# A change to a kernel

A Trainium2 kernel in Tile. Each change is traced through the code before it is run; then its result is given, and at the end why.

## The inputs

From the reference program:

~~~python
D_MODEL = 1024
BATCH = 1
SEQ = 1024
DEPTH = 1
DEC_BATCH = 1
DEC_SEQ = 64
PAST_LEN = 256
CHUNK = 64
SB_HEADS = 16
SB_HEAD_DIM = 64
SB_WIDTH = SB_HEADS * SB_HEAD_DIM
CONV_CH = D_MODEL
CONV_WIDTH = 31
MEM_TOKENS = 256
MEM_HEADS = 4
MEM_HEAD_DIM = D_MODEL // MEM_HEADS
MEM_WIDTH = MEM_HEADS * MEM_HEAD_DIM
N_BRANCH = 3
FFN_DIM = 2816
FFN_CONV_WIDTH = 3
Q_BLOCK = 128
NORM_EPS = 1e-6
IN_WIDTH = 3 * SB_WIDTH + 2 * CONV_CH + MEM_WIDTH + N_BRANCH * D_MODEL
kernel_name = 'stickbreak_conformer_memory_streaming_encoder'
_drawn_inputs = setup_inputs
def setup_inputs(seed: int = 0) -> dict:
    key = jax.random.key(seed)
    ks = iter(jax.random.split(key, 40))
    def nrm(shape, scale=1.0):
        return jax.random.normal(next(ks), shape, jnp.float32) * scale
    def gain(shape):
        return 1.0 + nrm(shape, 0.02)
    L = DEPTH
    return {
        'x_prompt': nrm((BATCH, SEQ, D_MODEL)),
        'x_sample': nrm((DEC_BATCH, DEC_SEQ, D_MODEL)),
        'mem_prompt': nrm((BATCH, MEM_TOKENS, D_MODEL)),
        'cache_sb_k': nrm((L, DEC_BATCH, SB_HEADS, PAST_LEN, SB_HEAD_DIM)),
        'cache_sb_v': nrm((L, DEC_BATCH, SB_HEADS, PAST_LEN, SB_HEAD_DIM)),
        'state_conv': nrm((L, DEC_BATCH, CONV_WIDTH - 1, CONV_CH), 0.5),
        'state_ffn_conv': nrm((L, DEC_BATCH, FFN_CONV_WIDTH - 1, 2 * FFN_DIM)),
        'cache_mem_k': nrm((L, DEC_BATCH, MEM_HEADS, MEM_TOKENS, MEM_HEAD_DIM)),
        'cache_mem_v': nrm((L, DEC_BATCH, MEM_HEADS, MEM_TOKENS, MEM_HEAD_DIM)),
        'g_mem': gain((L, D_MODEL)),
        'w_mem_kv': nrm((L, D_MODEL, 2 * MEM_WIDTH), D_MODEL ** -0.5),
        'g_mix_pre': gain((L, D_MODEL)),
        'g_mix_post': gain((L, D_MODEL)),
        'w_in': nrm((L, D_MODEL, IN_WIDTH), D_MODEL ** -0.5),
        'w_sb_o': nrm((L, SB_WIDTH, D_MODEL), SB_WIDTH ** -0.5),
        'conv_dw_w': nrm((L, CONV_WIDTH, CONV_CH), CONV_WIDTH ** -0.5),
        'conv_dw_b': nrm((L, CONV_CH), 0.02),
        'conv_ln_g': gain((L, CONV_CH)),
        'conv_ln_b': nrm((L, CONV_CH), 0.02),
        'w_conv_o': nrm((L, CONV_CH, D_MODEL), CONV_CH ** -0.5),
        'w_mem_o': nrm((L, MEM_WIDTH, D_MODEL), MEM_WIDTH ** -0.5),
        'w_out': nrm((L, D_MODEL, D_MODEL), D_MODEL ** -0.5),
        'g_ffn_pre': gain((L, D_MODEL)),
        'g_ffn_post': gain((L, D_MODEL)),
        'w_ffn_up': nrm((L, D_MODEL, 2 * FFN_DIM), D_MODEL ** -0.5),
        'ffn_dw_w': nrm((L, FFN_CONV_WIDTH, 2 * FFN_DIM), FFN_CONV_WIDTH ** -0.5),
        'w_ffn_down': nrm((L, FFN_DIM, D_MODEL), FFN_DIM ** -0.5),
    }
def setup_inputs(seed=0):
    import zlib
    import numpy as np
    out = dict(_drawn_inputs(seed))
    spreads = {}
    factors = {'g_mem': 8.071,
     'g_mix_post': 3.441,
     'conv_ln_g': 4.233,
     'conv_ln_b': 5.188,
     'g_ffn_pre': 2.871,
     'g_ffn_post': 17.99,
     'cache_sb_k': 3.071}
    for name, (base, spread) in spreads.items():
        noise = np.random.default_rng([zlib.crc32(name.encode()), seed]).standard_normal(out[name].shape)
        drawn = base * np.exp(spread * noise) if base else spread * noise
        out[name] = __import__('jax').numpy.asarray(drawn.astype(out[name].dtype))
    for name, factor in factors.items():
        out[name] = (out[name] * factor).astype(out[name].dtype)
    return out
~~~

## The kernel

This version passes the check below. Parts that the changes do not touch are left out, as marked.

~~~python
from contextlib import ExitStack
import concourse.bass as bass
import concourse.tile as tile
from concourse import mybir
from concourse.masks import make_identity, make_upper_triangular
from concourse._compat import with_exitstack
F32 = mybir.dt.float32
F32R = mybir.dt.float32r
BF16 = mybir.dt.bfloat16
AF = mybir.ActivationFunctionType
ALU = mybir.AluOpType
AX = mybir.AxisListType
PSUM = bass.MemoryType.PSUM
DRAM = bass.MemoryType.DRAM
P = 128
D = 1024
NK = D // P
TP = 1024
TS = 64
T = TP + TS
# ... lines 21 to 27 left out
NO = TP + 2 + TS
HW = 4 * 274
CH = ((0, 364), (364, 362), (726, 362))
# ... lines 31 to 44 left out
def encoder_step(ctx: ExitStack, tc: tile.TileContext, I, O):
    nc = tc.nc
    ACT, DVE, POOL, PE, SP = nc.scalar, nc.vector, nc.gpsimd, nc.tensor, nc.sync
    cp = ctx.enter_context(tc.tile_pool(name="cp", bufs=1))
    held = ctx.enter_context(ExitStack())
    wp = held.enter_context(tc.tile_pool(name="wp", bufs=2, reuse_waits="tile"))
    hp = held.enter_context(tc.tile_pool(name="hp", bufs=NK, reuse_waits="tile"))
    banks = ctx.enter_context(ExitStack())
    pp = banks.enter_context(tc.tile_pool(name="pp", bufs=2, space=PSUM))
    dp = ctx.enter_context(tc.tile_pool(name="dp", bufs=1, space=DRAM))
    def bank(tag, name):
        return pp.tile([P, 512], F32, tag=tag, name=name, bufs={"mm": 3, "av": 1}.get(tag, 2))
# ... lines 57 to 64 left out
    mean = cp.tile([P, P], F32, name="mean")
    POOL.memset(mean, 1.0 / D)
# ... lines 67 to 81 left out
    def split(hi, lo, src):
        ACT.copy(out=hi, in_=src)
        DVE.tensor_tensor(out=lo, in0=src, in1=hi.bitcast(F32), op=ALU.subtract)
    def split_scaled(hi, lo, src, col):
        ACT.activation(hi, src, AF.Copy, scale=col)
        DVE.scalar_tensor_tensor(
            out=lo, in0=src, scalar=col, in1=hi.bitcast(F32), op0=ALU.mult, op1=ALU.subtract
# ... lines 89 to 91 left out
    units = [(nm, i) for i in range(NK) for nm in ("cb", "ca", "qm", "ga", "gb")] + [("gc", i) for i in range(NK)]
    base = {"cb": CB, "ca": CA, "qm": CM, "ga": GA, "gb": GB, "gc": GC}
# ... lines 94 to 104 left out
            r = wp.tile([P, NK, P], F32, tag="wraw", name=f"wraw{i}", bufs=3)
# ... lines 106 to 114 left out
            hi = wp.tile([P, NK, P], F32R, tag="whi", name=f"whi{i}")
# ... lines 116 to 118 left out
    def next_w(ahead=2):
# ... lines 120 to 127 left out
        raws.pop(i, None)
        return ready.pop(i)
# ... lines 130 to 135 left out
    def dense_steps(r, chunks, evac, name, kouter=False, ahead=2, tags=("mm",) * 3, lag=0):
        w = next_w(ahead)
        if kouter:
            ps = [bank(tags[i], f"{name}_{i}") for i in range(len(chunks))]
            order = [(k + lag * (ci == 2), ci, k) for k in range(NK) for ci in range(len(chunks))]
            for _, ci, k in sorted(order):
                t0, n = chunks[ci]
                mms(ps[ci][:, :n], w, r, k, (slice(None), slice(t0, t0 + n)), k == 0, k == NK - 1)
                if k == NK - 1:
                    evac(ps[ci][:, :n], t0, n)
                yield k == NK - 1
            return
        for ci, (t0, n) in enumerate(chunks):
            ps = bank(tags[ci], f"{name}_{ci}")
            for k in range(NK):
                mms(ps[:, :n], w, r, k, (slice(None), slice(t0, t0 + n)), k == 0, k == NK - 1)
                if k == NK - 1:
                    evac(ps[:, :n], t0, n)
                yield k == NK - 1
    def dense(*args, **kw):
        for end in dense_steps(*args, **kw):
            if end:
                yield
    def run(g):
        for _ in g:
            pass
    def act_rows(name):
        hi = [hp.tile([P, HW], F32R, tag="ah", name=f"{name}h{k}")[:, :T] for k in range(NK)]
        lo = [hp.tile([P, HW], F32R, tag="al", name=f"{name}l{k}")[:, :T] for k in range(NK)]
        return hi, lo
    def rstd_of(ms, n, pool, name, tag="rstd", bufs=4):
        r = pool.tile([P, 1], F32, tag=tag, name=name, bufs=bufs)
        POOL.tensor_scalar(out=r[:n], in0=ms[:n], scalar1=EPS, scalar2=None, op0=ALU.add)
        POOL.tensor_tensor(out=r[:n], in0=r[:n], in1=mhalf[:n], op=ALU.pow)
        return r
    def segs(t0, n, gap):
        out = []
        if t0 < TP:
            m = min(n, TP - t0)
            out.append((0, m, t0))
        if t0 + n > TP:
            s = max(t0, TP)
            out.append((s - t0, t0 + n - s, s + gap))
        return out
    def layer_norm(t, tile_of):
# ... lines 181 to 190 stand in the diff
        PE.matmul(mu[:, :n], mean, s[:, :n], start=True, stop=True)
# ... lines 192 to 206 stand in the diff
        yield
        rs = bank("z", f"lrs{t}")
        PE.matmul(rs[:, :n], mean[:n, :], dg[:n, :n], start=True, stop=True)
# ... lines 210 to 217 stand in the diff
    with ExitStack() as st:
        ep = st.enter_context(tc.tile_pool(name="ep", bufs=1, reuse_waits="tile"))
        cw = ep.tile([P, 248], F32, name="cw")
        cst = ep.tile([P, NK * 30], F32, name="cst")
        grow = ep.tile([NK, P], F32, tag="cs", name="grow", bufs=2)
        SP.dma_start(out=grow, in_=I["g_mem"][0].rearrange("(r c) -> r c", c=P))
        def token_tile(src, n, name, tag):
            xt = ep.tile([P, D], F32, tag=tag, name=name, bufs={"qm": 4, "sg": 1}.get(tag, 2))
            SP.dma_start(out=xt[:n], in_=src)
            return xt
        def rstd_raw(xt, n, name, tag="rstd", bufs=4):
            junk = ep.tile([P, D], BF16, tag="junk", name=f"junk_{name}", bufs=1)
            ms = ep.tile([P, 1], F32, tag="ms", name=f"ms_{name}", bufs=4)
            ACT.activation(junk[:n], xt[:n], AF.Square, scale=1.0 / 32.0, accum_out=ms[:n])
            return rstd_of(ms, n, ep, f"rstd_{name}", tag, bufs)
        def norm(xt, n, name):
            r = rstd_raw(xt, n, name)
            DVE.tensor_scalar_mul(xt[:n], xt[:n], r[:n, 0:1])
        def turn(tiles, hi, lo, t0, gcol, name):
            n = sum(m for _, m in tiles)
            def piece(k):
                ps = bank("z" if k % 2 else "tr", f"{name}_{k}")
                o = 0
                for xt, m in tiles:
                    PE.transpose(ps[:, o : o + m], xt[:m, k * P : (k + 1) * P], ident[:m, :m])
                    o += m
                split_scaled(hi(k)[:, t0 : t0 + n], lo(k)[:, t0 : t0 + n], ps[:, :n], gcol[:, k : k + 1])
            return [lambda k=k: piece(k) for k in range(NK)]
        def x_tile(t):
            src = I["x_prompt"][0][t * P : (t + 1) * P, :] if t < 8 else I["x_sample"][0]
            return token_tile(src, rows_of(t), f"x{t}", XTAG[t])
        def vec_in(rows, n, c):
            ps = bank("tr", f"vecT{c}")
            PE.transpose(ps[:, :n], rows, ident[:n, :n])
            (DVE.tensor_copy if c == 0 else ACT.copy)(out=vec[:, c : c + n], in_=ps[:, :n])
        XTAG = ("qm",) * 4 + ("gt", "gt", "u", "u", "sg")
        hT = act_rows("h")
# ... lines 255 to 262 left out
        def vec_rows():
            rows = ep.tile([40, P], F32, tag="cs", name="vrows", bufs=2)
# ... lines 265 to 267 left out
        def x_group(ts):
            return [lambda t=t: norm(xts[t], rows_of(t), f"x{t}") for t in ts] + turn(
                [(xts[t], rows_of(t)) for t in ts], lambda k: hT[0][k], lambda k: hT[1][k], ts[0] * P, g_pre_c, f"xT{ts[0]}"
            )
        def small_inputs():
            r31 = ep.tile([124, 2, P], F32, tag="kf", name="r31", bufs=2)
            SP.dma_start(out=r31, in_=I["conv_dw_w"][0].rearrange("t (k c) -> (t k) c", c=P).rearrange("(a r) c -> r a c", r=124))
            r3 = ep.tile([66, 2, P], F32, tag="kf", name="r3", bufs=2)
            SP.dma_start(out=r3, in_=I["ffn_dw_w"][0].rearrange("t (k c) -> (t k) c", c=P).rearrange("(a r) c -> r a c", r=66))
            rst = ep.tile([30, D], F32, tag="acc", name="rst", bufs=2)
            SP.dma_start(out=rst, in_=I["state_conv"][0, 0])
            rfs = ep.tile([88, P], F32, tag="cs", name="rfs", bufs=2)
# ... lines 280 to 300 left out
        with tc.manual_schedule(engines={mybir.EngineType.Activation}):
# ... lines 302 to 306 left out
        def mem_kv(kv):
            acc = [bank(tag, f"mkv{kv}_{i}") for i, tag in enumerate(("mm", "mm", "mm", "av"))]
            for k in range(NK):
                wh, wl = (w.rearrange("p k c -> p (k c)") for w in next_w())
                for i, ps in enumerate(acc):
# ... lines 312 to 316 left out
                if k < NK - 1:
                    yield
            stage = []
            for a in range(2):
                st = ep.tile([P, D], F32, tag="ost", name=f"mst{kv}{a}", bufs=2)
                ACT.activation(st[:, 0:512], acc[2 * a], AF.Copy, scale=rmem[a][:, 0:1])
                DVE.tensor_scalar_mul(st[:, 512:D], acc[2 * a + 1], rmem[a][:, 0:1])
# ... lines 324 to 329 left out
            yield
# ... lines 331 to 344 left out
        bg = []
        owed = [0.0]
        def drain(n):
            owed[0] += n
            while owed[0] >= 1 and bg:
                bg.pop(0)()
                owed[0] -= 1
            owed[0] = min(owed[0], 1.0)
        def conv_ops(i, u):
            acc = ep.tile([P, 1118], F32, tag="acc", name=f"acc{i}", bufs=2)
            def first():
                ACT.activation(acc, u[:, 0:1118], AF.Identity, bias=cb_c[:, i : i + 1], scale=cw[:, i : i + 1])
            def tap(t):
                DVE.scalar_tensor_tensor(
                    out=acc, in0=u[:, t : t + 1118], scalar=cw[:, t * 8 + i : t * 8 + i + 1], in1=acc,
                    op0=ALU.mult, op1=ALU.add,
                )
            def last():
                SP.dma_start(out=d_cc[i * P : (i + 1) * P, 0:TP], in_=acc[:, 0:TP])
                SP.dma_start(out=d_cc[i * P : (i + 1) * P, TP:T], in_=acc[:, 1054:1118])
            return [first] + [lambda t=t: tap(t) for t in range(1, 31)] + [last]
        def conv_state(i, u):
            tp = bank("tr", f"cs{i}")
            PE.transpose(tp[:30, 0:P], u[:, 1024:1054], ident)
            PE.transpose(tp[:30, P : 2 * P], u[:, 1118:1148], ident)
            cs = ep.tile([30, 2 * P], F32, tag="cs", name=f"cso{i}", bufs=2)
            ACT.copy(out=cs, in_=tp[:30, : 2 * P])
            SP.dma_start(out=O["conv_state_prompt"][0, 0][:, i * P : (i + 1) * P], in_=cs[:, 0:P])
            SP.dma_start(out=O["conv_state_sample"][0, 0][:, i * P : (i + 1) * P], in_=cs[:, P : 2 * P])
        def mem_attention(h, qh, ql):
            ost = [ep.tile([P, T], F32, tag="ost", name=f"ost{h}{j}", bufs=2) for j in range(2)]
            kr = ep.tile([P, 2, 256], F32, tag="mst", name=f"ckr{h}", bufs=2)
# ... lines 377 to 379 left out
            ckh = ep.tile([P, 2, 256], F32R, tag="ck", name=f"ckh{h}", bufs=2)
            ckl = ep.tile([P, 2, 256], F32R, tag="ck", name=f"ckl{h}", bufs=2)
# ... lines 382 to 386 left out
            yield
# ... lines 388 to 394 left out
            def softmax(sc, n, m, pt, name):
                mx = ep.tile([P, 2], F32, tag="mx", name=f"mx{name}", bufs=4)
                sm = ep.tile([P, 2], F32, tag="sm", name=f"sm{name}", bufs=4)
                DVE.tensor_reduce(
                    out=mx[:n, :m], in_=sc[:n, : 256 * m].rearrange("p (a b) -> p a b", b=256), op=ALU.max, axis=AX.X
                )
                DVE.tensor_scalar_mul(mx[:n, :m], mx[:n, :m], -1.0 / 16.0)
                for a in range(m):
                    ACT.activation(
                        pt[:n, a, :], sc[:n, a * 256 : (a + 1) * 256], AF.Exp, bias=mx[:n, a : a + 1],
                        scale=1.0 / 16.0, accum_out=sm[:n, a : a + 1],
                    )
                DVE.reciprocal(sm[:n, :m], sm[:n, :m])
                for a in range(m):
                    DVE.tensor_scalar_mul(pt[:n, a, :], pt[:n, a, :], sm[:n, a : a + 1])
            for g in range(2):
                pt = ep.tile([P, 4, 256], F32, tag="b", name=f"mp{h}{g}", bufs=4)
                for b in range(2):
                    sc = bank("z", f"msc{h}{g}{b}")
                    for a in range(2):
                        scores(sc[:, a * 256 : (a + 1) * 256], 4 * g + 2 * b + a, mkh[h], mkl[h])
                    softmax(sc, P, 2, pt[:, 2 * b : 2 * b + 2, :], f"{h}{g}{b}")
                    yield
                yield
                ph = ep.tile([P, 2, 512], F32R, tag="b", name=f"mph{h}{g}", bufs=4)
                pl = ep.tile([P, 2, 512], F32R, tag="b", name=f"mpl{h}{g}", bufs=4)
                for a in range(2):
                    tp = bank("tr", f"mpT{h}{g}{a}")
                    for t in range(4):
                        PE.transpose(tp[:, t * P : (t + 1) * P], pt[:, t, a * P : (a + 1) * P], ident)
                    split(ph[:, a, :], pl[:, a, :], tp)
                yield
                for j in range(2):
                    o = bank("z", f"mo{h}{g}{j}")
                    c = slice(h * 256 + j * P, h * 256 + (j + 1) * P)
                    for a in range(2):
                        PE.matmul(o, mvh[a][:, c], ph[:, a, :], start=a == 0, stop=False)
                        PE.matmul(o, mvh[a][:, c], pl[:, a, :], start=False, stop=False)
                        PE.matmul(o, mvl[a][:, c], ph[:, a, :], start=False, stop=a == 1)
                    ACT.copy(out=ost[j][:, g * 512 : (g + 1) * 512], in_=o)
                yield
            sc = bank("z", f"msc{h}s")
# ... lines 437 to 447 stand in the diff
                    PE.matmul(
                        o[:, j * TS : (j + 1) * TS], vr[:, a, j * P : (j + 1) * P], pf[:, a * TS : (a + 1) * TS],
                        start=a == 0, stop=a == 1,
                    )
            for j in range(2):
                ACT.copy(out=ost[j][:, TP:T], in_=o[:, j * TS : (j + 1) * TS])
                SP.dma_start(out=d_om[(2 * h + j) * P : (2 * h + j + 1) * P, :], in_=ost[j])
            yield
        mem_gens = []
        def step_mem(n=1):
            for _ in range(n):
                while mem_gens:
                    try:
                        next(mem_gens[0])
# ... lines 462 to 473 stand in the diff
        def conv_b(i):
            sg = ep.tile([P, T], F32, tag="sg", name=f"sg{i}", bufs=1)
            u = ep.tile([P, 1148], F32, tag="u", name=f"u{i}", bufs=2)
            us[i] = (sg, u)
            def evac(ps, t0, n):
                ACT.activation(sg[:, t0 : t0 + n], ps, AF.Sigmoid)
            yield from dense(hT, CH, evac, f"cb{i}")
        def conv_a(i):
            sg, u = us[i]
            def evac(ps, t0, n):
                for o, m, c in segs(t0, n, 60):
                    c0 = c + 30 if c < TP else c
                    DVE.tensor_tensor(
                        out=u[:, c0 : c0 + m], in0=ps[:, o : o + m], in1=sg[:, t0 + o : t0 + o + m], op=ALU.mult
                    )
            yield from dense(hT, CH, evac, f"ca{i}")
        def start_conv(i):
            drain(len(bg))
            _, u = us.pop(i)
            POOL.memset(u[:, 0:30], 0.0)
            POOL.tensor_copy(out=u[:, 1054:1084], in_=cst[:, i * 30 : (i + 1) * 30])
            bg.extend(conv_ops(i, u))
            conv_state(i, u)
        def mem_q(i):
            qmh[i] = ep.tile([P, T], F32R, tag="qm", name=f"qmh{i}", bufs=4)
            qml[i] = ep.tile([P, T], F32R, tag="qm", name=f"qml{i}", bufs=4)
            def evac(ps, t0, n):
                split(qmh[i][:, t0 : t0 + n], qml[i][:, t0 : t0 + n], ps)
            yield from dense(hT, CH, evac, f"qm{i}")
        def pace(g, ops):
            for _ in g:
                drain(ops)
                step_mem()
        todo = [None] * 3
        vrows = []
        slab = 0
        for kv in range(2):
            for _ in mem_kv(kv):
                slab += 1
                if slab == 6:
                    rmem += [rstd_raw(mt[i], P, f"mem{i}", "rmem", 2) for i in range(2)]
                if slab < NT:
                    xts.append(x_tile(slab))
                if slab == 1:
                    vrows.append(vec_rows())
                if slab == 2:
                    vec_in(vrows[0], 40, NK)
                if slab in (4, 8, 9):
                    todo += x_group({4: (0, 1, 2, 3), 8: (4, 5, 6, 7), 9: (8,)}[slab])
                if slab == 8:
                    todo += [lambda h=h: key_turn(h) for h in range(4)]
                if slab == 10:
                    todo.append(small_inputs)
                for _ in range(4):
                    if todo and (f := todo.pop(0)):
                        f()
# ... lines 530 to 540 stand in the diff
            elif nm == "ca":
                pace(conv_a(i), 2.2)
                start_conv(i)
            elif nm == "qm":
                pace(mem_q(i), 2.2)
# ... lines 546 to 565 stand in the diff
            step_mem()
        while live:
            g = live.pop(0)
            if next(g, 0) is None:
# ... lines 570 to 577 stand in the diff
        kept = []
        def project(p, S):
            waiting = []
            def free():
                return p < 2 or all(u.over for u in weave.units[p - 2])
            def keep_q():
                if "qd" not in S:
                    for nm in ("qd", "ql"):
                        S[nm] = [ap.tile([P, T], F32R, tag=nm, name=f"{nm}{p}{i}", bufs=4) for i in range(2)]
                for ps, t0, n in waiting:
                    c = slice(t0, t0 + n)
                    split(S["qd"][0][:, c], S["ql"][0][:, c], ps)
                    weave.work((n, n))
                waiting.clear()
            for end in dense_steps(hT, QCH, lambda *a: waiting.append(a), f"q{p}"):
                if waiting and free():
                    keep_q()
                yield end
            if waiting:
                weave.until(free)
                keep_q()
            for q in (S["qd"], S["ql"]):
                for d, s, e in ((1, 64, 64), (1, 0, 64), (0, 64, 0)):
                    SP.dma_start(out=q[d][s : s + 64, :].bitcast(F32), in_=q[0][e : e + 64, :].bitcast(F32))
            vpast = ap.tile([P, 2, P], F32, tag="vpr", name=f"vpr{p}", bufs=2)
            def load_past(dst, src):
                for i in range(2):
                    SP.dma_start(
                        out=dst[:, :, 64 * i : 64 * i + 64], in_=src[0, 0, 2 * p + i].rearrange("(a p) d -> p a d", p=P)
                    )
            load_past(vpast, I["cache_sb_v"])
            S["vpast"] = vpast
            def token_major(ps, t0, n, nm, out_p, out_s, after=None, guard=None):
                weave.until(lambda: len(kept) < 2)
                kept.append((nm, t0))
                f = ap.tile([P, 384], F32, tag="kvf", name=f"{nm}f{p}_{t0}", bufs=2)
                ACT.copy(out=f[:, :n], in_=ps)
                done = weave.work((n, 0))
                def turn():
                    kept.remove((nm, t0))
                    tp = bank("tr", f"{nm}T{p}_{t0}")
# ... lines 619 to 624 left out
                    sg = ap.tile([P, 384], F32, tag="kvs", name=f"{nm}s{p}_{t0}", bufs=2)
                    ACT.copy(out=sg[:, : m * P], in_=tp[:, : m * P])
                    if after:
                        after(tp, m)
                    for i in range(2):
                        SP.dma_start(
                            out=out_p[0, 0, 2 * p + i, t0 : t0 + m * P].rearrange("(a p) d -> p a d", p=P),
                            in_=sg[:, : m * P].rearrange("p (a c) -> p a c", c=P)[:, :, 64 * i : 64 * i + 64],
                        )
                    if rest:
                        sn = sg[P - rest :, m * P : m * P + P]
                        ACT.copy(out=sn, in_=tp[P - rest :, m * P : m * P + P])
                        if nm == "v":
                            DVE.tensor_copy(out=S["vn"][P - rest :, :], in_=sn)
                        for i in range(2):
                            SP.dma_start(out=out_s[0, 0, 2 * p + i], in_=sn[:, 64 * i : 64 * i + 64])
                weave.late(turn, done, n, after is not None, guard)
# ... lines 642 to 646 left out
            def k_split(dst, ps, c):
                n = c.stop - c.start
                hi = ap.tile([P, 384], F32R, tag="kh", name=f"kh{p}_{n}_{c.start}", bufs=2)
# ... lines 650 to 663 left out
            yield from dense_steps(hT, QCH, evac_k, f"k{p}")
# ... lines 665 to 679 left out
            yield from dense_steps(hT, QCH, evac_v, f"v{p}", kouter=p == NK - 1, lag=3)
        def stick(rows, groups, n, be, r):
            for zt, c0, m in groups:
                ACT.activation(be[:rows, c0 : c0 + m], zt[:rows, :m], AF.Sigmoid, scale=0.125)
                ACT.activation(r[:rows, c0 : c0 + m], zt[:rows, :m], AF.Sigmoid, scale=-0.125)
        def sticks(rows, n, be, r):
            rv = r[:rows, 0:n][:, ::-1]
            DVE.tensor_tensor_scan(out=rv, data0=rv, data1=rv, initial=1.0, op0=ALU.mult, op1=ALU.min)
            DVE.tensor_tensor(out=be[:rows, 0 : n - 1], in0=be[:rows, 0 : n - 1], in1=r[:rows, 1:n], op=ALU.mult)
        def unit(p, S, i, c):
            hr = slice(64 * i, 64 * i + 64)
            qd, ql, ks = S["qd"][i], S["ql"][i], S["ks"][i]
            bes, scores, rest = [], [], []
            def score(tb, gi, k0, m, cell):
                q = slice(tb * P, (tb + 1) * P)
                n = P * (tb + 1)
                if gi == 0:
                    if tb < 4:
                        be = ap.tile([P, 512], F32, tag="bes", name=f"be{p}{i}{tb}", bufs=4)
                        cell.append(ap.tile([P, 512], F32, tag="rs", name=f"r{p}{i}{tb}", bufs=2))
# ... lines 700 to 702 left out
                    bes.append(be)
                z = bank("z", f"z{p}{i}{tb}_{k0}")
                kk = slice(k0, k0 + m)
                PE.matmul(z[:, :m], qd[:, q], ks[:, kk], start=True, stop=False)
                dg = k0 <= tb * P < k0 + m
                PE.matmul(z[:, :m], ql[:, q], ks[:, kk], start=False, stop=not dg)
                if dg:
                    o = tb * P - k0
                    PE.matmul(z[:, o : o + P], identb, maskb, start=False, stop=True)
                be, r = bes[-1], cell[0]
# ... lines 713 to 722 left out
            acc = []
            def turn(b):
# ... lines 725 to 727 left out
                if b < c:
                    for a in range(2):
                        for e in range(2):
                            o = a * 256 + e * P
                            PE.transpose(tp[:, o : o + P], bes[e][:, (2 * b + a) * P : (2 * b + a + 1) * P], ident)
                    split(hi, lo, tp)
                    order = ((2 * b, 0, 0), (2 * b + 1, 0, 256))
                else:
                    PE.transpose(tp[:, 0:P], bes[1][:, (2 * c + 1) * P : (2 * c + 2) * P], ident)
                    for e in range(2):
                        PE.transpose(tp[:, (1 + e) * P : (2 + e) * P], bes[e][:, 2 * c * P : (2 * c + 1) * P], ident)
                    split(hi[:, 0:384], lo[:, 0:384], tp[:, 0:384])
                    order = ((2 * c, 0, P), (2 * c + 1, P, 0))
                split_of[b] = (hi, lo, order)
            def values(b):
                if b == 0:
                    acc.append(bank("av", f"av{p}{i}{c}"))
                av = acc[0]
                hi, lo, order = split_of.pop(b)
                for j, t0, o in order:
# ... lines 748 to 750 left out
                if b == c:
# ... lines 752 to 754 left out
                    os_ = ap.tile([P, 256], F32, tag="os", name=f"os{p}{i}{c}", bufs=2)
                    DVE.tensor_tensor(out=os_[hr, :], in0=av[hr, :256], in1=tmp[hr, :], op=ALU.add)
# ... lines 757 to 759 left out
        def sample_unit(p, S, i):
# ... lines 761 to 764 left out
            def scores():
# ... lines 766 to 771 left out
                be = ap.tile([P, 512], F32, tag="bes", name=f"bes{p}{i}", bufs=4)
                r = ap.tile([P, 512], F32, tag="rs", name=f"rs{p}{i}", bufs=2)
# ... lines 774 to 776 left out
            def turn():
# ... lines 778 to 781 left out
                sf = ap.tile([P, 3 * TS], F32, tag="sf", name=f"sf{p}{i}", bufs=1)
                ACT.copy(
                    out=sf.rearrange("p (a t) -> p a t", a=3),
                    in_=tp[:, : 3 * P].rearrange("p (a t) -> p a t", a=3)[:, :, P - TS :],
                )
                cell.append(sf)
            def values():
                sf = cell[1]
                av = bank("av", f"avs{p}{i}")
                for a in range(2):
                    PE.matmul(av[:, :TS], S["vpast"][:, a, :], sf[:, a * TS : (a + 1) * TS], start=a == 0, stop=False)
                PE.matmul(av[:, :TS], S["vn"], sf[:, 2 * TS :], start=False, stop=True)
                os_ = ap.tile([P, 256], F32, tag="os", name=f"oss{p}{i}", bufs=2)
# ... lines 795 to 801 left out
        class Line:
# ... lines 803 to 816 left out
            def end(self):
                return self.busy[-1][1] if self.busy else 0.0
        class Weave:
# ... lines 820 to 834 left out
            def work(self, sizes, at=None):
                at = (self.now if at is None else at) + self.HOP
# ... lines 837 to 841 left out
            def add(self, units):
# ... lines 843 to 847 left out
            def value(self, force):
# ... lines 849 to 851 left out
                self.vq.pop(0)
# ... lines 853 to 858 left out
            def later(self, force):
# ... lines 860 to 864 left out
                self.lq.pop(0)
# ... lines 866 to 871 left out
            def turn(self, force):
# ... lines 873 to 875 left out
                self.tq.pop(0)
# ... lines 877 to 881 left out
                g, long = u.values.pop(0)
# ... lines 883 to 886 left out
            def score(self, force):
# ... lines 888 to 890 left out
                behind = max(self.act.end, self.dve.end) - self.now > self.BACK
                if not force and (self.zq_ready > self.now or self.z_free[-2] > self.now or self.r_free[-2] > self.now or behind):
                    return 0.0
                self.zq.pop(0)
# ... lines 895 to 903 left out
                    done = self.dve.put(done, self.dve_time(scan))
                    self.r_free.append(done)
                    u.ready = max(u.ready, done + 0.15)
                if last:
                    self.tq += [(u, g, k, i == 0, i == len(u.turns) - 1) for i, (g, k) in enumerate(u.turns)]
                return took
            def take(self, force=False):
                for queue, piece in ((self.vq, self.value), (self.lq, self.later), (self.tq, self.turn), (self.zq, self.score)):
                    if queue and (took := piece(force)):
                        self.now += took
                        return took
                return 0.0
            def left(self):
                return self.zq or self.tq or self.vq or self.lq
            def mix(self, steps):
                for i, _ in enumerate(steps):
                    if i % (3 * NK) == 0:
                        self.work((1024, 1024))
                    self.now += self.STEP
                    while self.left() and self.take():
                        pass
            def until(self, cond):
                n = 0
                while not cond():
                    if not self.take():
                        self.now += 0.1
                        n += 1
                        if n > 60:
                            self.take(force=True)
                            n = 0
            def finish(self):
                self.until(lambda: not self.left())
        weave = Weave()
        def attend(p, S):
            units = []
            for i in range(2):
# ... lines 940 to 961 stand in the diff
                yield
            while live:
                g = live.pop(0)
                if next(g, 0) is None:
                    live.append(g)
        S = {}
        weave.mix(beside_norms(project(0, S)))
        for p in range(NK - 1):
            attend(p, S)
            S = {}
            weave.mix(project(p + 1, S))
        attend(NK - 1, S)
        mem_ops = act_rows("om")
        def mem_row(k):
            raw = ap.tile([P, T], F32, tag="qd", name=f"omr{k}", bufs=4)
            SP.dma_start(out=raw, in_=d_om[k * P : (k + 1) * P, :])
            split(mem_ops[0][k], mem_ops[1][k], raw)
        for k in range(5):
            mem_row(k)
        for _ in range(8):
            if not weave.take():
                weave.now += 0.46
        def silu_row(k):
            raw = ap.tile([P, T], F32, tag="qd", name=f"cvr{k}", bufs=4)
            SP.dma_start(out=raw, in_=d_silu[k * P : (k + 1) * P, :])
            return raw
        def mem_out(m):
            gt = ap.tile([P, T], F32, tag="ks", name=f"mgt{m}", bufs=4)
            SP.dma_start(out=gt, in_=d_gate[2][m * P : (m + 1) * P, :])
            def evac(ps, t0, n):
                DVE.tensor_tensor(out=gt[:, t0 : t0 + n], in0=ps, in1=gt[:, t0 : t0 + n], op=ALU.mult)
            late_rows = list(range(5, NK)) if m == 0 else []
            for i, end in enumerate(dense_steps(mem_ops, CH, evac, f"mo{m}", kouter=m in (0, NK - 1))):
                if late_rows and i % 3 == 0:
                    mem_row(late_rows.pop(0))
                yield end
# ... lines 998 to 1007 left out
    NG = 274
    RW = 2 + 4 * NG
    right = ctx.enter_context(ExitStack())
    op = right.enter_context(tc.tile_pool(name="op", bufs=1, side="right", reuse_waits="tile"))
# ... lines 1012 to 1019 left out
    def project_out(j, ops, name, before, after):
        for m in range(NK):
# ... lines 1022 to 1025 left out
            def evac(ps, t0, n):
                g = gt[:, t0 : t0 + n]
                DVE.tensor_tensor(out=g, in0=ps, in1=g, op=ALU.mult)
                mg = merged[:, m, t0 : t0 + n]
                DVE.tensor_tensor(out=mg, in0=mg, in1=g, op=ALU.add)
            last = name == "sb" and m == NK - 1
            run(dense(
                ops, CH, evac, f"{name}{m}", kouter=m in (0, NK - 1) and not last,
# ... lines 1034 to 1039 left out
    X, ws = [None, None], []
# ... lines 1041 to 1043 left out
    def sub(out, a, b):
        DVE.tensor_tensor(out=out, in0=a, in1=b, op=ALU.subtract)
    y_tiles = tuple(range(NT))
    ow = ctx.enter_context(ExitStack())
    opw = ow.enter_context(tc.tile_pool(name="opw", bufs=1, reuse_waits="tile"))
# ... lines 1049 to 1051 left out
        raw = wp.tile([P, D], F32, tag="wraw", name=f"wor{k}", bufs=3)
# ... lines 1053 to 1064 left out
    def turn_bank(name):
        return bank("tr", name) if ff is None else ff.tile([P, 2, 512], F32, tag="ff", name=name, bufs=4)[:, 0, :]
    def turn_some(dt, gap=0.6, rest=1.2):
        now[0] += dt
        if turns and turns[0][0] <= now[0] and turned[0] + gap <= now[0]:
            turns.pop(0)[1]()
            turned[0] = now[0]
        if others and othered[0] + rest <= now[0]:
            others.pop(0)()
            othered[0] = now[0]
    def residual(t):
        xt = wp.tile([P, D], F32, tag="wraw", name=f"xr{t}", bufs=3)
# ... lines 1077 to 1082 left out
        hi = wp.tile([P, NK, P], F32R, tag="whi", name=f"mgh{t}")
# ... lines 1084 to 1091 left out
    def finish(t, xt, ys):
# ... lines 1093 to 1096 left out
        if t == 8:
            ysum = op.tile([P, T], F32, tag="row", name="ysum", bufs=4)[:, :D]
            for e in range(2):
                c = slice(e * 512, e * 512 + 512)
                ACT.copy(out=ysum[:n, c], in_=ys[e][TS : 2 * TS, :])
                DVE.tensor_tensor(out=ysum[:n, c], in0=ysum[:n, c], in1=ys[e][:n, :], op=ALU.add)
# ... lines 1103 to 1105 left out
        POOL.tensor_tensor(out=ms[:n, 0:1], in0=ms[:n, 0:1], in1=ms[:n, 1:2], op=ALU.add)
        r = rstd_of(ms[:, 0:1], n, op, f"or{t}")
        for e in range(2):
            c = slice(e * 512, e * 512 + 512)
            DVE.scalar_tensor_tensor(out=tt[:n, c], in0=yv[e], scalar=r[:n, 0:1], in1=gpost[:n, c], op0=ALU.mult, op1=ALU.mult)
        DVE.tensor_tensor(out=xt[:n], in0=xt[:n], in1=tt[:n], op=ALU.add)
# ... lines 1112 to 1115 left out
        DVE.tensor_scalar_mul(tt[:n], xt[:n], r2[:n, 0:1])
        return tt, n
    def turn_group(group, wait, then):
        t0 = group[0][0]
        c0 = 2 + (t0 * P if t0 < 8 else TP + 2)
        w = sum(m for _, _, m in group)
        def piece(k):
            ps = turn_bank(f"h2T{t0}_{k}")
            o = 0
            for _, xx, m in group:
# ... lines 1126 to 1133 left out
    def tiles_a():
        X[0] = x_tiles(
# ... lines 1136 to 1138 left out
    def sums(g, j0, j1):
        if g == 0 and X[0] is None:
# ... lines 1141 to 1143 left out
        def form(j, src):
            return lambda: split(*(x[:, :, j0:j1] for x in X[g][j]), src)
# ... lines 1146 to 1166 left out
    def w_tile(pool, tag, name, bufs=None):
# ... lines 1168 to 1172 left out
    for oi, t in enumerate(y_tiles):
# ... lines 1174 to 1178 left out
        elif oi + 1 == NT - 1:
            xts[y_tiles[oi + 1]] = residual(y_tiles[oi + 1])
        elif oi + 2 == NT - 1:
            gate_w.append(wp.tile([P, NK, P], F32, tag="wraw", name="gw0", bufs=3))
            value_w.append(op.tile([P, NK, P], F32, name="vw0"))
            w_load(0)
        ys = [bank("mm" if oi % 2 else "z", f"y{t}_{e}") for e in range(2)]
# ... lines 1186 to 1194 left out
        tt, n = finish(t, xts.pop(t), ys)
        group.append((t, tt, n))
        if t not in (0, 2, 5):
            then = THEN.get(group[0][0])
# ... lines 1199 to 1202 left out
    ff = banks.enter_context(tc.tile_pool(name="ff", bufs=4, space=PSUM, reuse_waits="tile"))
    bp = held.enter_context(tc.tile_pool(name="bp", bufs=1, reuse_waits="tile"))
    wf = [wp.tile([P, NK, P], F32R, tag=("whi", "wlo")[j % 2], name=f"wf{j}") for j in range(4)]
    wf.append(w_tile(op, "row", "wf4", 4).bitcast(F32R))
    wf.append(wp.tile([P, NK, P], F32, tag="wraw", name="wf5", bufs=3).bitcast(F32R))
    wf.append(w_tile(op, "row", "wf6", 4).bitcast(F32R))
    gate_w.append(wp.tile([P, NK, P], F32, tag="wraw", name="gw1", bufs=3))
# ... lines 1210 to 1213 left out
    def w_form(f, j):
# ... lines 1215 to 1219 left out
        if j == 1:
            DVE.tensor_tensor(out=s1, in0=w21, in1=w22, op=ALU.add)
            sub(s2, s1, w11)
        elif j == 2:
            sub(s3, w11, w21)
        elif j == 4:
# ... lines 1226 to 1230 left out
    def product(f, j, gs, steps=None):
        both = ff.tile([P, 2, 512], F32, tag="ff", name=f"ff{f}_{j}{gs[0]}", bufs=4)
        w = wf[j]
        for i, g in enumerate(gs):
            xh, xl = X[g][j]
            ps = both[:, i, :NG]
            for k in range(4):
# ... lines 1238 to 1240 left out
                if steps:
                    steps(0.4)
# ... lines 1243 to 1246 left out
        def add(out, a):
            DVE.tensor_tensor(out=out, in0=a, in1=ps, op=ALU.add)
# ... lines 1249 to 1251 left out
        elif j == P6:
            add(g2, g1)
        elif j == P7:
            add(v1, g2)
        elif j == P5:
            add(g2, g2)
            add(v2, v1)
        elif j == P3:
            add(g2, g2)
        elif j == P2:
            add(g1, g1)
        else:
            add(v1, v1)
    fl = flast.rearrange("p (r f) -> p f r", r=4)
    def conv(f, half):
        raw, m = mf[:, 2 * half + f % 2, :], half * NF + f
        acc = mf[:, 4 + (2 * f + half) % 3, 0:NO]
# ... lines 1269 to 1271 left out
        ACT.activation(acc, raw[:, 0:NO], AF.Copy, scale=fw[:, m : m + 1])
        for t in (1, 2):
            DVE.scalar_tensor_tensor(
                out=acc, in0=raw[:, t : NO + t], scalar=fw[:, t * 44 + m : t * 44 + m + 1], in1=acc,
                op0=ALU.mult, op1=ALU.add,
            )
        return acc
    accs = {}
    def after(f, j):
        if j == 0:
            accs[f] = conv(f, 0)
        elif j == 1:
            ACT.activation(accs[f], accs[f], AF.Gelu_apprx_tanh)
            accs[f, "v"] = conv(f, 1)
        elif j == 3:
            ga, va = accs.pop(f), accs.pop((f, "v"))
            DVE.tensor_tensor(out=ga, in0=ga, in1=va, op=ALU.mult)
# ... lines 1289 to 1292 left out
    X[1] = x_tiles(lambda j, e: bp.tile([P, 4, NG], F32R, name=f"xb{j}{e}"))
    for j in range(7):
        product(0, j, (0,), lambda dt: turn_some(dt, 0.7, 0.4))
    while turns or others:
# ... lines 1297 to 1312 left out
    yp = ctx.enter_context(tc.tile_pool(name="yp", bufs=8, space=PSUM, reuse_waits="tile"))
    gp = ctx.enter_context(tc.tile_pool(name="gp", bufs=1, reuse_waits="tile"))
# ... lines 1315 to 1323 left out
    def g_load(f0, nf, t0, nt):
        hi, lo = (gp.tile([P, GC], F32R, tag=f"g{e}", name=f"g{f0}_{t0}{e}", bufs=2) for e in "hl")
        n = nt * nf
        raw = gp.tile([P, GC], F32, tag="gr", name=f"g{f0}_{t0}r", bufs=2)[:, :n]
# ... lines 1328 to 1338 left out
    def down(y, f, g, i, c, e):
# ... lines 1340 to 1343 left out
        PE.matmul(y, gh[:, i, c], wl[:, HALF[e]], start=False, stop=last and gl is None)
        if gl is not None:
# ... lines 1346 to 1350 left out
    def close_half(t, y, e, o, ms):
        n = rows_of(t)
        c = HALF[e]
        if t == 8:
            ACT.copy(out=o[:n, c], in_=y[TS : 2 * TS, :])
            DVE.tensor_tensor(out=o[:n, c], in0=o[:n, c], in1=y[:n, :], op=ALU.add)
            y = o[:, c]
        ACT.activation(junk[:n], y[:n], AF.Square, scale=1.0 / 32.0, accum_out=ms[:n, e : e + 1])
        DVE.tensor_tensor(out=o[:n, c], in0=y[:n], in1=gpo[:n, c], op=ALU.mult)
    def close(t, o, ms):
        n = rows_of(t)
        r = gp.tile([P, 1], F32, tag="rstd", name=f"fr{t}", bufs=4)
        POOL.tensor_scalar(out=r[:n], in0=ms[:n, 1:2], scalar1=ms[:n, 0:1], scalar2=EPS, op0=ALU.add, op1=ALU.add)
        POOL.tensor_tensor(out=r[:n], in0=r[:n], in1=mhalf[:n], op=ALU.pow)
        dst = O["y_prompt"][0][t * P : (t + 1) * P, :] if t < 8 else O["y_sample"][0]
        x1 = x1s.pop(t)
        for c in HALF if t == 7 else (slice(0, D),):
            DVE.scalar_tensor_tensor(out=o[:n, c], in0=o[:n, c], scalar=r[:n, 0:1], in1=x1[:n, c], op0=ALU.mult, op1=ALU.add)
            SP.dma_start(out=dst[:, c], in_=o[:n, c])
    def y_banks(t):
        return [yp.tile([P, 512], F32, tag="y", name=f"dn{t}_{e}", bufs=8) for e in range(2)]
# ... lines 1372 to 1382 left out
    for f in range(NF):
# ... lines 1384 to 1390 left out
        if f == 5:
# ... lines 1392 to 1399 left out
            late = ctx.enter_context(tc.tile_pool(name="late", bufs=1, reuse_waits="tile"))
            gpo = late.tile([P, D], F32, name="gfpost")
            junk = late.tile([P, 512], BF16, name="junk")
# ... lines 1403 to 1423 left out
    for t in rest:
# ... lines 1425 to 1427 left out
        for f0, nf in CHUNK:
            i += 1
            load_chunk(i)
            g = loaded.pop((t, f0))
# ... lines 1432 to 1457 left out
def kernel(**inputs):
# ... lines 1459 to 1463 left out
    for name in _INS:
        a = np.ascontiguousarray(inputs[name])
        arrays[f"in_{name}"] = a
        ins[name] = nc.dram_tensor(f"in_{name}", a.shape, mybir.dt.from_np(a.dtype), kind="ExternalInput").ap()
    for name, shape in _OUTS:
        outs[name] = nc.dram_tensor(f"out_{name}", shape, F32, kind="ExternalOutput").ap()
# ... lines 1470 to 1472 left out
    return tuple(r.results[0][f"out_{name}"] for name, _ in _OUTS)
~~~

## The check

Each version is built for the chip and then run in the instruction-level simulator with its race detector on. The run must end, and the outputs must be finite and agree with the reference within bounds. A version can fail by a data race, a semaphore race, a deadlock, NaN or inf, wrong values, a read of memory that it has not written, or a refusal by the build. The simulator fills memory that was never written with NaN and refuses most reads of bytes that still belong to an earlier tile. Tile gives a tile its slot at its first write; tiles of one tag take their slots in the order in which the code first writes them, while other ready work may be reordered; a deadlock over slots is found when the kernel is built. The race detector takes semaphore waits and drains, with what follows from them, as order. Queue order serves between TensorE's matmuls and transposes, except in the row-tile case below; on another engine it does not order a compute instruction's write after an earlier compute instruction's read, whatever the distance. It also counts as data races, when nothing orders them, two engines on one PSUM bank and 32-partition quadrant, reads included; two matmuls from different row tiles of one tiling mode into one bank and quadrant; and two Pool instructions in which different Q7 cores both read or both write the same 16 partitions, the cores being counted from each operand's start partition. A wait on an engine's compute instruction covers its earlier compute instructions. Most reads of SBUF or PSUM bytes last written under another tensor's name are refused, padding included.

## Change 1, to the kernel above

~~~diff
--- before.py
+++ after.py
@@ -181,10 +181,12 @@
         n = rows_of(t)
         cols = slice(t * P, t * P + n)
         def big(kind):
-            return tile_of(kind, [P, NK * P], f"l{kind}{t}").rearrange("p (k t) -> p k t", k=NK)[:, :, :n]
+            return tile_of(kind, [P, NK * n], f"l{kind}{t}", t).rearrange("p (k t) -> p k t", k=NK)
         ct = big("c")
         SP.dma_start(out=ct, in_=d_cc[:, cols].rearrange("(k p) t -> p k t", p=P))
-        s = tile_of("s", [P, P], f"ls{t}")
+        yield
+        small = tile_of("s", [P, 3 * P], f"ls{t}", t)
+        s, v, dg = (small[:, P * i : P * i + P] for i in range(3))
         DVE.tensor_reduce(out=s[:, :n], in_=ct.rearrange("p k t -> p t k"), op=ALU.add, axis=AX.X)
         yield
         mu = bank("z", f"lmu{t}")
@@ -192,15 +194,13 @@
         DVE.tensor_tensor(out=ct, in0=ct, in1=mu[:, :n].unsqueeze(1).to_broadcast([P, NK, n]), op=ALU.subtract)
         sq = big("q")
         ACT.activation(sq, ct, AF.Square)
-        s = tile_of("v", [P, P], f"lv{t}")
-        DVE.tensor_reduce(out=s[:, :n], in_=sq.rearrange("p k t -> p t k"), op=ALU.add, axis=AX.X)
+        DVE.tensor_reduce(out=v[:, :n], in_=sq.rearrange("p k t -> p t k"), op=ALU.add, axis=AX.X)
         yield
         var = bank("av", f"lvar{t}")
-        PE.matmul(var[:n, 0:1], s[:, :n], mean[:, 0:1], start=True, stop=True)
+        PE.matmul(var[:n, 0:1], v[:, :n], mean[:, 0:1], start=True, stop=True)
         vr = lnr[:n, t : t + 1]
         ACT.activation(vr, var[:n, 0:1], AF.Identity, bias=epsc[:n, 0:1])
         POOL.tensor_tensor(out=vr, in0=vr, in1=mhalf[:n], op=ALU.pow)
-        dg = tile_of("d", [P, P], f"ld{t}")
         DVE.tensor_scalar(
             out=dg[:n, :n], in0=ident[:n, :n], scalar1=vr, scalar2=float(D), op0=ALU.mult, op1=ALU.mult
         )
@@ -210,8 +210,9 @@
         DVE.tensor_tensor(out=ct, in0=ct, in1=rs[:, :n].unsqueeze(1).to_broadcast([P, NK, n]), op=ALU.mult)
         for k in range(NK):
             ACT.activation(ct[:, k, :], ct[:, k, :], AF.Identity, bias=lb_c[:, k : k + 1], scale=lg_c[:, k : k + 1])
-        ACT.activation(sq, ct, AF.Sigmoid)
-        DVE.tensor_tensor(out=ct, in0=ct, in1=sq, op=ALU.mult)
+        sg = big("q")
+        ACT.activation(sg, ct, AF.Sigmoid)
+        DVE.tensor_tensor(out=ct, in0=ct, in1=sg, op=ALU.mult)
         SP.dma_start(out=d_silu[:, cols].rearrange("(k p) t -> p k t", p=P), in_=ct)
         yield
     norms = list(range(NT))
@@ -437,11 +438,13 @@
             scores(sc[:TS, :256], 8, ckh, ckl)
             pt = ep.tile([TS, 1, 256], F32, tag="pts", name=f"mp{h}s", bufs=1)
             softmax(sc, TS, 1, pt, f"{h}s")
+            yield
             tp = bank("tr", f"mpT{h}s")
             for a in range(2):
                 PE.transpose(tp[:, a * TS : (a + 1) * TS], pt[:, 0, a * P : (a + 1) * P], ident[:TS, :TS])
             pf = ep.tile([P, 2 * TS], F32, tag="cs", name=f"mpf{h}", bufs=2)
             ACT.copy(out=pf, in_=tp[:, : 2 * TS])
+            yield
             o = bank("z", f"mo{h}s")
             for j in range(2):
                 for a in range(2):
@@ -462,12 +465,12 @@
                         break
                     except StopIteration:
                         mem_gens.pop(0)
-        def gate(j, i):
+        def gate(j, i, steps=dense):
             gt = ep.tile([P, T], F32, tag="gt", name=f"gt{j}_{i}", bufs=2)
             def evac(ps, t0, n):
                 ACT.activation(gt[:, t0 : t0 + n], ps, AF.Sigmoid)
-            for _ in dense(hT, CH, evac, f"g{j}_{i}"):
-                yield
+            for end in steps(hT, CH, evac, f"g{j}_{i}"):
+                yield end
             SP.dma_start(out=d_gate[j][i * P : (i + 1) * P, :], in_=gt)
         qmh, qml = {}, {}
         us = {}
@@ -530,11 +533,16 @@
         todo += [lambda a=a: value_split(a) for a in range(2)]
         for f in todo:
             f()
-        def ep_tile(kind, shape, name):
-            tag, bufs = {"c": ("qm", 4), "q": ("u", 2), "s": ("mst", 2), "v": ("ck", 2), "d": ("cs", 2)}[kind]
+        def ep_tile(kind, shape, name, t):
+            tag, bufs = {
+                "q": (("u", 2),) * 8,
+                "s": (("mst", 2), ("mst", 2), ("junk", 1)) * 3,
+                "c": (("acc", 2),) * 2 + (("sg", 1),) + (("qm", 4),) * 4 + (("acc", 2),),
+            }[kind][t]
             return ep.tile(shape, F32, tag=tag, name=name, bufs=bufs)
         live = []
         ticks = 0
+        order = ctx.enter_context(ExitStack())
         for nm, i in units:
             if nm == "cb":
                 pace(conv_b(i), 2.2)
@@ -546,20 +554,23 @@
                 if i % 2:
                     mem_gens.append(mem_attention(i // 2, [qmh[i - 1], qmh[i]], [qml[i - 1], qml[i]]))
             elif nm == "gc":
-                for _ in gate(2, i):
-                    step_mem()
+                if i == 2:
+                    order.enter_context(tc.manual_schedule(engines={mybir.EngineType.PE}))
+                for end in gate(2, i, dense_steps):
+                    if end:
+                        step_mem()
                     if bg:
-                        drain(3)
-                    elif not mem_gens:
-                        ticks += 2.6
-                        while ticks >= 1:
-                            ticks -= 1
-                            if len(live) < 3 and norms and len(norms) > 1:
-                                live.append(layer_norm(norms.pop(0), ep_tile))
-                            if live:
-                                g = live.pop(0)
-                                if next(g, 0) is None:
-                                    live.append(g)
+                        if end:
+                            drain(3)
+                        continue
+                    ticks += 1
+                    if ticks % 4 == 0:
+                        if len(live) < 3 and len(norms) > 2:
+                            live.append(layer_norm(norms.pop(0), ep_tile))
+                        if live:
+                            g = live.pop(0)
+                            if next(g, 0) is None:
+                                live.append(g)
             else:
                 pace(gate(("ga", "gb").index(nm), i), 1.8)
         while mem_gens:
@@ -570,8 +581,6 @@
                 live.append(g)
     with ExitStack() as st:
         ap = st.enter_context(tc.tile_pool(name="atp", bufs=1, reuse_waits="tile"))
-        order = ctx.enter_context(ExitStack())
-        order.enter_context(tc.manual_schedule(engines={mybir.EngineType.PE}))
         vn_of = [ap.tile([P, P], F32, name=f"vn{i}") for i in range(2)]
         for i in range(2):
             POOL.memset(vn_of[i][0 : P - TS, :], 0.0)
@@ -940,22 +949,19 @@
                 units += [unit(p, S, i, c) for c in (0, 2, 1, 3)] + [sample_unit(p, S, i)]
             weave.units.append(units)
             weave.add(units)
-        def ap_tile(kind, shape, name):
-            tag, bufs, w = {
-                "c": ("be7", 1, 1024), "q": ("r1", 1, 1024), "s": ("os", 2, 256), "v": ("os", 2, 256), "d": ("sf", 1, 192)
-            }[kind]
+        def ap_tile(kind, shape, name, t):
+            tag, bufs, w = {"c": ("be7", 1, 1024), "q": ("r1", 1, 1024), "s": ("rs", 2, 512)}[kind]
+            if t == 8 and kind != "s":
+                tag, bufs, w = "bes", 4, 512
             return ap.tile([P, w], F32, tag=tag, name=name, bufs=bufs)[:, : shape[1]]
         def beside_norms(steps):
             live, count = [], 0
             for _ in steps:
                 count += 1
-                if count in (1, 2) and norms:
-                    live.append(layer_norm(norms.pop(0), ap_tile))
-                    next(live[-1])
-                if count >= 30 and count % 5 == 0:
-                    if len(live) < 2 and norms:
-                        live.append(layer_norm(norms.pop(0), ap_tile))
-                    if live:
+                if count == 1:
+                    live += [layer_norm(t, ap_tile) for t in norms]
+                if count == 1 or count >= 15 and count % 5 == 0:
+                    for _ in range(len(live) if count == 1 else min(1, len(live))):
                         g = live.pop(0)
                         if next(g, 0) is None:
                             live.append(g)
~~~

### Trace

1. The diff, in order:
   - `layer_norm`: `big` asks for `[P, NK * n]`. A `yield` follows the `ct` DMA. One `small` tile of `[P, 3 * P]` holds `s`, `v`, `dg`. The Sigmoid goes to a second `big("q")`.
   - `mem_attention`: two more yields in the sample part (`pts`, `cs`).
   - `gate`: takes `steps` and yields `end`.
   - `ep_tile`: tags picked by `t` (`u`; `mst`/`junk`; `acc`/`sg`/`qm`).
   - `order` is created earlier, and manual PE order is entered at gc unit 2.
   - The gc loop visits a norm every fourth matmul step, and `len(norms) > 2` leaves two norms.
   - `ap_tile`: `be7`, `r1`, `rs`, and `bes` for t = 8. `beside_norms` starts the remaining norms at count 1.

2. Does `small` leave bytes unwritten before a read? `DVE.tensor_reduce(out=s[:, :n]` precedes the `mu` matmul on `s[:, :n]`. The second reduce writes `v[:, :n]` before the `var` matmul reads it. `dg[:n, :n]` is written by `DVE.tensor_scalar` before the `rs` matmul reads `dg[:n, :n]`. The regions are columns 0..127, 128..255, 256..383 under one tile name. The operands sit in SBUF, with partition starts at 0. Every read is covered.

3. Do the shapes fit? For t < 8, n = 128 and `big` is 1024 floats. `u` is 1148, `acc` 1118, `sg` and `qm` 1088. `small` is 384 floats, 1536 bytes: `mst` has 2048 bytes and `junk` is 1024 BF16, also 2048. For t = 8, n = 64 and 512 floats match `w = 512` of `bes`; `rs` gives 512. No named tag grows, so no space total is needed.

4. When do the norms start? `start_conv(7)` queues 1 + 30 + 1 = 32 ops. Units qm7, ga7, gb7 drain 6.6 + 5.4 + 5.4 = 17.4 plus a carried fraction, so 17 or 18 ops. gc0 takes 9 more. gc1 takes 3 at its first end and up to 3 at its second, which reaches 32 either way. That second end is step 16 of 24, and it hits `continue`. Steps 17 to 24 give ticks 1 to 8, so visits V1 and V2 fall in gc1. Each of gc2 to gc7 adds 24 ticks, so there are (8 + 144) / 4 = 38 visits.

5. Where is memory head 3 then? Its yields as printed are 1 for the setup, 5 for each `g`, and 3 in the sample part: 14. `step_mem` runs 3 times each in ga7, gb7, gc0, gc1 (12), then at two ends of gc2. The final part, whose matmuls read `vr` and `pf`, is therefore emitted at step 16 of gc2. Norms 0 to 2 do overlap this head; the old code waited for `mem_gens` to empty.

6. Run the queue. V1: norm 0 part 1. V2: norm 0 part 2. V3: norm 1 part 1. V4: norm 0 part 3. V5: norm 2 part 1. V6: norm 1 part 2, at tick 24, gc2 step 16, after `step_mem` in the same trip. V8: norm 2 part 2. Norm 0 reads `dg` at V10 and ends at V13. Norm 3 is added at V14; norm 1 ends at V18, norm 4 comes at V19; norm 2 ends at V20, norm 5 comes at V21; norm 3 ends at V31 and norm 6 comes at V32. By V38 all of 0 to 6 have started, and `while live` completes number 6. So `norms` holds exactly 7 and 8.

7. Can `mst` close a cycle once PE order is fixed? The printed head holds `kr`, which feeds `ckh`/`ckl` at setup. The allocation of `vr` is in left-out lines, so take the demanding case that it is `mst` too. `small` 0 is first written at V2 and can take the slot of `kr`. `small` 1 comes at V6, after the last `vr` matmul in code order. Its wait therefore points backwards. Later, `small` 3 at V19 and `small` 4 at V24 follow the ends of 0 (V10) and 1 (V15). `small` 6 at V37 follows 3's last read at V28. `junk` is taken at V8 and V26, with norm 2 finished reading `dg` at V17. No holder still has a future access when its slot is needed.

8. Can `qm` close one? `c` for t = 3 is requested when norm 3 first runs, at V16 (tick 64, gc4). Head 3 ended in gc2, so `qmh`/`qml` 6 and 7 have no later readers. Norms 3 to 6 take four slots once each. Norms 0 and 1 use `acc` after the last `conv_ops`, and norm 2 uses `sg` after `conv_a(7)`. `d_cc` is a DRAM tile with both store pieces emitted before `ct` reads it, and the Trainium skill says a DMA that reads another's bytes needs a completion wait, which Tile's dependence tracking supplies. All waits point backwards here too.

9. `u` has two slots but three norms are live. `sq` is now written and last read inside part 3, since the second reduce consumes it before the yield. `sg` is written and read inside part 5. So no `u` tile is held across a yield, and three live norms need no third slot. Had the Sigmoid still reused `sq`, that tile would have been held from part 3 to part 5.

10. Do banks collide? `mu` and `rs` (`z`) and `var` (`av`) are each read out before the part's yield, and so are the memory head's `sc`, `tp` and `o`. The gate accumulates in `mm`. Norm matmuls can now land inside a gate accumulation group. The Trainium skill says `first_mm` clears bits over its own 2 KiB bank and the written quadrants; the norm banks differ from the open `mm` bank, so the partial sum survives. Matmuls complete in program order, and readers have Tile's bank waits.

11. The memory yields: `pts` (bufs 1) is held until the next part of the same head; the next head is about 30 steps away. `pf` in `cs` (bufs 2) may meet one `cso` tile, which does not outlive `conv_state`.

12. The attention side: at count 1, `range(len(live))` evaluates to 2 and both norms emit their DMA. Visits at 15, 20 and so on do one part each; whatever remains runs in `while live`, before `attend(0)`. Norm 7 uses `be7` and one-part `r1` tiles; norm 8 keeps one `bes` and briefly uses another of four; the two `small` tiles fill `rs`. The printed users of `bes` and `rs` are the attention units, not yet queued. `norms` is not emptied, but only the generators made at count 1 run. No slot is wanted by two live holders.

13. `gate` through `pace` yields `None` values, which `pace` ignores; the gc loop gets booleans. `order` still lives in `ctx`, as before. Indices reach `[t]` = 6 in `ep_tile`, inside all three tuples.

14. Weighing: no fault was found. The riskiest new access is `small` 1 in `mst`, alongside head 3 under manual PE order. It is closed because `step_mem()` at gc2's second end emits the last `vr` read before V6. The remaining risk sits in left-out allocations. The forecast is that the version passes.

Verdict before the run: it passes the check (chance of passing: 83 in 100).

### Result

The version passed the check.

## Why change 1 passed

A near version deadlocked:

~~~text
DeadlockException: Deadlock detected!
Tile lc7_6349 (needed by I-6350, InstDMACopy from kernel.py::186) is waiting for a slot of tag 'be7' of pool 'atp' (bufs=1); all of that tag's slots are held by lc6_6313.
Tile vpr2_7896 (needed by I-7897, InstDMACopy from kernel.py::613) is waiting for a slot of tag 'vpr' of pool 'atp' (bufs=2); all of that tag's slots are held by vpr0_6404, vpr1_6994.
Tile whi68_6760 (needed by I-6762, InstTensorCopy from kernel.py::83) is waiting for a slot of tag 'whi' of pool 'wp' (bufs=2); all of that tag's slots are held by whi66_6414, whi67_6552.
[cut]
~~~

From that version to this one (the hunks that bear on the fault; 3 others are left out):

~~~diff
--- before.py
+++ after.py
@@ -554,4 +555,6 @@
                     mem_gens.append(mem_attention(i // 2, [qmh[i - 1], qmh[i]], [qml[i - 1], qml[i]]))
             elif nm == "gc":
+                if i == 2:
+                    order.enter_context(tc.manual_schedule(engines={mybir.EngineType.PE}))
                 for end in gate(2, i, dense_steps):
                     if end:
@@ -560,10 +563,8 @@
                         if end:
                             drain(3)
-                        if not bg:
-                            order.enter_context(tc.manual_schedule(engines={mybir.EngineType.PE}))
                         continue
                     ticks += 1
-                    if ticks % 5 == 0:
-                        if len(live) < 3 and len(norms) > 1:
+                    if ticks % 4 == 0:
+                        if len(live) < 3 and len(norms) > 2:
                             live.append(layer_norm(norms.pop(0), ep_tile))
                         if live:
@@ -950,7 +951,7 @@
             weave.add(units)
         def ap_tile(kind, shape, name, t):
-            tag, bufs, w = {
-                "c": ("be7", 1, 1024), "q": ("r1", 1, 1024), "s": ("os", 2, 256), "v": ("os", 2, 256), "d": ("sf", 1, 192)
-            }[kind]
+            tag, bufs, w = {"c": ("be7", 1, 1024), "q": ("r1", 1, 1024), "s": ("rs", 2, 512)}[kind]
+            if t == 8 and kind != "s":
+                tag, bufs, w = "bes", 4, 512
             return ap.tile([P, w], F32, tag=tag, name=name, bufs=bufs)[:, : shape[1]]
         def beside_norms(steps):
@@ -960,6 +961,6 @@
                 if count == 1:
                     live += [layer_norm(t, ap_tile) for t in norms]
-                if count in (1, 10) or count >= 30 and count % 5 == 0:
-                    if live:
+                if count == 1 or count >= 15 and count % 5 == 0:
+                    for _ in range(len(live) if count == 1 else min(1, len(live))):
                         g = live.pop(0)
                         if next(g, 0) is None:
~~~

The likeliest place to break was `be7`, which has `bufs=1`. Each norm holds `ct` from its load to its final store, and norms advance in turns. The near version counted 8 + 144 = 152 ticks and visited at `ticks % 5`, so 30 times. Norms 0 to 5 had opened by then. Norm 6 opens only at visit 32, so 6, 7 and 8 fell to `ap_tile`, all with `c` in `be7`.

The message names this: `lc7_6349` waits for `be7`, held by `lc6_6313`. Likely closing edge: under the manual TensorE order norm 7's `mu` matmul precedes norm 6's `var` and `rs` matmuls. It needs `lc7`, while `lc6` frees its slot only after its own `rs` matmul. The `vpr` and `whi` waits look secondary.

The passing version visits at `ticks % 4`, so 38 times. Norm 6 opens at visit 32 and finishes in the first `while live`. `len(norms) > 2` leaves 7 and 8; `if t == 8 and kind != "s"` sends norm 8 to `bes`. Norm 7 is then alone in `be7`, and `rs` has two slots for two `small` tiles. The rule, from the message and Tile's slot behaviour: under a manual TensorE order, a slot must not wait on a holder whose matmuls are queued behind the waiter's.

The trace in hindsight. Steps 6 and 12 decided it together: 38 visits leave `norms` with exactly 7 and 8, and these use `be7` and `bes` apart, with two `rs` slots. Recounted: 152 ticks, 38 visits, 14 memory parts with the last at step 16 of the third gate unit, and norm 6 opening at visit 32. Step 14 names `small` 1 in `mst` as riskiest; the near run shows the danger at `be7`, which step 12 had closed. Steps 5, 7 and 8 rest partly on left-out lines (memory setup, the `vr` allocation, `d_cc`). The pass settles the slot doubts for this build; it settles nothing about the chip.

To carry over. When interleaved generators hold tiles under a manual TensorE order, count the visits to learn how many are live at each stage, and check that none needs a slot whose holder still has matmuls queued behind the waiter's.
